# A change to a kernel

A Trainium2 kernel in raw Bass. Each change is traced through the code before it is run; then its result is given, and at the end why.

## The inputs

From the reference program:

~~~python
D_MODEL = 1024
BATCH = 1
SEQ = 256
DEPTH = 2
N_EVEN = (DEPTH + 1) // 2
N_ODD = DEPTH // 2
DN_ALPHA = (2.0 * DEPTH) ** 0.25
DN_BETA = (8.0 * DEPTH) ** -0.25
LN_EPS = 1e-5
NEG = -1e30
Q_BLOCK = 128
GM_WIDTH = D_MODEL // 2
GM_GROUPS = 4
GM_GROUP_DIM = GM_WIDTH // GM_GROUPS
GM_CHUNK = 128
MLA_HEADS = 8
MLA_NOPE = 64
MLA_ROPE = 32
MLA_V = 64
MLA_Q_RANK = D_MODEL // 4
MLA_KV_RANK = D_MODEL // 8
ROPE_BASE = 10000.0
AB_IN = 2 * GM_WIDTH + MLA_Q_RANK + MLA_KV_RANK + MLA_ROPE
AB_MIX = GM_WIDTH + MLA_HEADS * MLA_V
AB_SPLITS = (GM_WIDTH, 2 * GM_WIDTH, 2 * GM_WIDTH + MLA_Q_RANK,
             2 * GM_WIDTH + MLA_Q_RANK + MLA_KV_RANK)
NSA_HEADS = 16
NSA_GROUPS = 2
NSA_HPG = NSA_HEADS // NSA_GROUPS
NSA_DH = 64
NSA_CMP_LEN = 32
NSA_CMP_STRIDE = 16
NSA_CMP_HIDDEN = 256
NSA_SEL_LEN = 64
NSA_TOPK = 8
NSA_SEL_QBLOCK = 64
NSA_WINDOW = 512
NSA_BRANCHES = 3
NSA_KV = NSA_GROUPS * NSA_DH
C_MIX = NSA_HEADS * NSA_DH
NSA_FORCE = 1e4
MOE_GROUPS = 4
def setup_inputs(seed=0):
    out = dict(first_inputs(seed))
    for name, value in second_inputs(seed + 1).items():
        if name != "x":
            out[name + "_2"] = value
    return out
def setup_inputs(seed=0):
    import zlib
    import numpy as np
    out = dict(_drawn_inputs(seed))
    spreads = {}
    factors = {'ab_gm_ln_b': 7.038,
     'ab_mla_q_norm': 5.566,
     'ab_mla_kv_norm': 3.625,
     'c_cmp_pos': 3.972,
     'c_gate_b': 5.108,
     'moe_b_rg': 5.027,
     'moe_b_re': 5.488,
     'norm_mix_2': 7.652,
     'norm_ffn_2': 3.483,
     'attn_q_norm_2': 8.0,
     'attn_k_norm_2': 8.0,
     'moe_b_rg_2': 7.678,
     'moe_b_re_2': 6.547,
     'final_norm_2': 2.834}
    for name, (base, spread) in spreads.items():
        noise = np.random.default_rng([zlib.crc32(name.encode()), seed]).standard_normal(out[name].shape)
        drawn = base * np.exp(spread * noise) if base else spread * noise
        out[name] = __import__('jax').numpy.asarray(drawn.astype(out[name].dtype))
    for name, factor in factors.items():
        out[name] = (out[name] * factor).astype(out[name].dtype)
    return out
~~~

## The kernel

This version passes the check below. Parts that the changes do not touch are left out, as marked.

~~~python
from contextlib import ExitStack
import numpy as np
import concourse.bass as bass
from concourse import mybir
F32 = mybir.dt.float32
I32 = mybir.dt.int32
ALU = mybir.AluOpType
ACT = mybir.ActivationFunctionType
AX = mybir.AxisListType
P = 128
D = 1024
TOK = 256
TT = TOK // P
KC = D // P
# ... lines 15 to 17 left out
SLOT = 4096
# ... lines 19 to 22 left out
SIDE = P // CAP
# ... lines 24 to 32 left out
LN_EPS, RMS_EPS = 1e-5, 1e-6
CONSTS = 9
class Phase:
    def __init__(self, kind, layer, fn=0):
        self.kind, self.layer, self.fn = kind, layer, fn
        self.slot0 = 0
        self.moe = 0
        self.xt = 0
# ... lines 41 to 47 left out
def run_parts(fn, i):
    if fn == FN1:
        return [(i // 2, 2 * (i % 2), 0), (i // 2, 2 * (i % 2) + 1, 0)]
    half, w, pair = (i // 4, i // 2 % 2, i % 2) if i < 8 else ((i - 8) // 2, 2, i % 2)
# ... lines 52 to 54 left out
        self.slot, self.use, self.after = slot, use, after
def ring_places(plan):
    places = []
    last = {}
    uses = [0] * DEEP
    for ph in plan:
# ... lines 61 to 76 left out
def build_model(nc, a, out, plan):
    at = ring_places(plan)
    with ExitStack() as ctx:
        def sb(name, shape, dt=F32):
            return ctx.enter_context(nc.sbuf_tensor(name, shape, dt))
        def sem(name):
            return ctx.enter_context(nc.semaphore(name))
        ring = sb("ring", [P, RING, SLOT])
        X = sb("X", [P, TT, D])
        XT = sb("XT", [P, KC, TOK])
        HM = sb("HM", [P, TT, D])
        gain = sb("gain", [P, D])
        shift = sb("shift", [P, D])
# ... lines 90 to 96 stand in the diff
        work = sb("work", [P, 11248])
        wr = sb("wr", [P, KC, 4 + NE])
        br = sb("br", [4 + NE, 1])
        ident = sb("ident", [P, P])
        ones = sb("ones", [P, P])
        zeros = sb("zeros", [P, P])
        before = sb("before", [P, P])
# ... lines 104 to 107 left out
        stat = sb("stat", [P, 64])
# ... lines 109 to 111 left out
        acc = ctx.enter_context(nc.psum_tensor("acc", [P, TT, D], F32))
        pa = ctx.enter_context(nc.psum_tensor("pa", [P, 2, 512], F32))
        pb = ctx.enter_context(nc.psum_tensor("pb", [P, 2, 512], F32))
# ... lines 115 to 117 left out
        full = [sem(f"slot{i}_full") for i in range(DEEP)]
        freed = sem("slot_freed")
        h_ready = sem("h_ready")
        xt_ps = sem("xt_ps")
        xt_ready = sem("xt_ready")
# ... lines 123 to 129 left out
        var_ready = sem("var_ready")
# ... lines 131 to 136 left out
        S = {}
# ... lines 138 to 148 left out
        def slot(q):
            i = at[q].slot
            return ring[:, i, :] if i < RING else lent[i - RING]
        def slot_wait(eng, q):
            eng.wait_ge(full[at[q].slot], FILL * at[q].use)
# ... lines 154 to 160 left out
        def bc(v, shape):
            return v.to_broadcast(shape)
# ... lines 163 to 182 left out
        def input_wait(eng, ph, t=TT - 1):
# ... lines 184 to 188 left out
        def transpose_tensor(pe, src, ph=None):
# ... lines 190 to 199 left out
        def transpose_vector(dve, n, dst):
            dve.wait_ge(xt_ps, 2 * n + 2)
            nc.vector.tensor_copy(dst[:, :, P:TOK], by_chunk(pb)).then_inc(xt_ready, 1)
# ... lines 203 to 217 left out
        def pow_pool(pool, cols, eps=None):
            n = served.next()
            pool.wait_ge(var_ready, n)
            x = stat[:, cols]
            if eps is not None:
                nc.gpsimd.tensor_scalar(x, x, eps, None, ALU.add).then_inc(eps_added, 1)
                pool.wait_ge(eps_added, n)
            else:
                pool.sem_inc(eps_added, 1)
            nc.gpsimd.tensor_tensor(x, x, half[:, 0:cols.stop - cols.start], ALU.pow).then_inc(rstd_ready, 1)
        def tile_pows(pool, eps, between=None):
# ... lines 229 to 232 left out
        def rstd_wait(dve):
            dve.wait_ge(rstd_ready, awaited.next())
        def ln_vector(dve, ph, link, mixed=False):
# ... lines 236 to 254 left out
        def mod_of(i):
            return mod[:, i * D:(i + 1) * D]
        def square_scalar(act, x, col, to=junk, ready=var_ready):
# ... lines 258 to 260 left out
        def squares_scalar(act, first, to=junk):
# ... lines 262 to 372 left out
        def router_vector(dve, ph, link):
# ... lines 374 to 397 left out
            v.tensor_tensor(dif, l2, l1, ALU.subtract).then_inc(rexp_in, 1)
# ... lines 399 to 417 left out
            dve.sem_inc(extra_ready, 1)
        def whole_sync(sp, ph, g):
            names = moe_names(ph)
            for i in range(moe_slots(ph.fn)):
                q = ph.slot0 + g * moe_slots(ph.fn) + i
                if at[q].after is None and at[q].slot >= RING:
                    lent_wait(sp, ph, at[q].slot)
                w, j, half = run_parts(ph.fn, i)[0]
                src = names[w][g * SIDE + j:g * SIDE + j + 2].rearrange("j (h p r) f -> h p j (r f)", h=ph.fn // FN1, p=P)[half]
                slot_free(sp, q)
                sp.dma_start(slot(q).rearrange("p (j f) -> p j f", j=2), src).then_inc(full[at[q].slot], FILL)
        def lent_wait(sp, ph, i):
            mixer = plan[ph.i - 1]
            if i == DEEP - 1 and ph.fn == FN2:
# ... lines 432 to 440 stand in the diff
            n = moe_slots(ph.fn)
            n_down = ph.fn // P
            rows = SLOT // (2 * SIDE * ph.fn)
            for i in range(n):
                dst = slot_of(i)
                wait_free(i)
                if i < n - n_down:
                    for m, w in enumerate((gate, up)):
                        h = ph.fn // FN1
                        per = moe_slots(ph.fn) - n_down
                        src = w[ex].rearrange("j (h p c r) f -> h c p j (r f)", h=h, p=P, r=rows)[i * h // per, i % (per // h)]
                        sp.dma_start(dst[:, m * SLOT // 2:(m + 1) * SLOT // 2].rearrange("p (j f) -> p j f", j=SIDE), src).then_inc(fills(i), inc)
                else:
                    for m in range(2):
                        c = i - (n - n_down)
                        src = down[bass.ds(g * SIDE + m * 2, 2)].rearrange("j (h p c) f -> h c p j f", p=P, c=2)[c // 2, c % 2]
                        sp.dma_start(dst[:, m * SLOT // 2:(m + 1) * SLOT // 2].rearrange("p (j f) -> p j f", j=2), src).then_inc(fills(i), inc)
# ... lines 458 to 496 left out
        def round_tensor(pe, ph, r, t, wait_full, free, slot_of, whole=False):
# ... lines 498 to 624 left out
        def moe_other(eng, ph, body, last=False):
# ... lines 626 to 670 left out
        MODC = 6 * D // 512
# ... lines 672 to 676 left out
        c_mod = work[:, 9200:9200 + 2 * D]
        d_bank = acc[:, 0, 512:D]
        cond_ready, cond_silu = sem("cond_ready"), sem("cond_silu")
        part_copied, row_ps, row_copied, sel_ready = sem("part_copied"), sem("row_ps"), sem("row_copied"), sem("selectors_ready")
        work_free = sem("work_free")
        bias_loaded = sem("bias_loaded")
        rows_moved = [sem(f"rows_moved{i}") for i in range(2)]
        def rows_count(layer, n):
            done = 0
            for l in range(layer + 1):
                for m in range(n % 2, MODC if l < layer else n + 1, 2):
# ... lines 688 to 693 stand in the diff
            for n in range(MODC):
                q = ph.slot_mod + n
                dst = slot(q).rearrange("p (k c) -> p k c", k=KC)
                src = w[:, n * 512:(n + 1) * 512].rearrange("(k p) c -> p k c", p=P)
                slot_fill(sp, q, [(dst[:, 0:4, :], src[:, 0:4, :]), (dst[:, 4:8, :], src[:, 4:8, :])])
        def cond_vector(dve, layer):
            nc.vector.memset(d_cond, 0.0).then_inc(cond_ready, 1)
        def cond_scalar(act, ph, layer):
            act.wait_ge(cond_ready, layer + 1)
            nc.scalar.activation(d_cond[:, :, 0:2], raw[:, :].rearrange("p (c k) -> p k c", c=2), ACT.Silu).then_inc(cond_silu, 1)
        def between(block, ph, layer, early):
            def step(eng, i):
                n = early + i // 2
                if i % 2 and n < MODC:
                    block(eng, ph, layer, n, early)
            return step
        def block_tensor(pe, ph, layer, n, early):
            if n == 0:
                pe.wait_ge(cond_silu, layer + 1)
            else:
                pe.wait_ge(part_copied, MODC * layer + n)
            q = ph.slot_mod + n
            slot_wait(pe, q)
            w = slot(q).rearrange("p (k c) -> p k c", k=KC)
            for r in range(2):
                for j in range(SIDE):
                    k = SIDE * r + j
                    last = nc.tensor.matmul(d_bank[j * CAP:(j + 1) * CAP, :], d_cond[:, k, :], w[:, k, :], start=(r == 0), stop=(r == 1))
            last.then_inc(freed, 1)
        def block_scalar(act, ph, layer, n, early):
            act.wait_ge(freed, ph.slot_mod + n + 1)
            if n >= 2:
                act.wait_ge(rows_moved[n % 2], rows_count(layer, n - 2))
            nc.scalar.copy(d_part(n, early), d_bank).then_inc(part_copied, 1)
        def rows_pool(pool, layer, early):
            if layer:
                pool.wait_ge(row_ps, MODC + CTXC)
            pool.dma_start(mod_rows[64:64 + MODC, :], a["b_mod_2"][layer].rearrange("(n c) -> n c", c=512)).then_inc(bias_loaded, 16)
            for n in range(MODC):
                pool.wait_ge(part_copied, MODC * layer + n + 1)
                part = d_part(n, early)
                pool.dma_start(mod_rows[4 * n:4 * n + 4, :], part[0:P:CAP, :]).then_inc(rows_moved[n % 2], 16)
                if layer == 0 and n < CTXC:
                    pool.dma_start(mod_rows[48 + 4 * n:52 + 4 * n, :], part[1:P:CAP, :]).then_inc(rows_moved[n % 2], 16)
# ... lines 738 to 756 left out
        def mod_scalar(act, ph):
            act.wait_ge(work_free, ph.layer + 1)
            for lo, hi in ((0, N_SHIFT_SCALE), (N_SHIFT_SCALE, MODC + CTXC)):
                nc.scalar.copy(d_sel[:, lo:hi, :], bc(select[:, lo:hi].unsqueeze(2), [P, hi - lo, P])).then_inc(sel_ready, 1)
            if ph.layer == 0:
# ... lines 762 to 765 left out
                for t in range(TT):
                    nc.scalar.mul(g_cx[:, t, :], ctx_in[:, t, :], stat[:, 34 + t:35 + t]).then_inc(cx_normed, 1)
            for i, n in enumerate(mod_blocks(ph)):
# ... lines 769 to 771 left out
                dst = mod[:, n * 512:(n + 1) * 512] if n < MODC else c_mod[:, (n - MODC) * 512:(n - MODC + 1) * 512]
                nc.scalar.copy(dst, mod_bank(i)).then_inc(row_copied, 1)
# ... lines 774 to 777 left out
        def stream_sync(sp, w, q0, n, kk, width):
            for i in range(n):
                dst = slot(q0 + i)[:, 0:kk * width].rearrange("p (k c) -> p k c", k=kk)
                src = weights_of(w, slice(0, width), kk, i)
# ... lines 782 to 785 left out
        t_e = area.take(2, 2 * 512)
        t_m = area.take(2, 4)
        t_s = area.take(2, 4)
        s_done, s_masked, s_max, s_exp = sem("scores_done"), sem("scores_masked"), sem("scores_max"), sem("scores_exp")
        s_sumr, s_norm, s_pt, s_ptc, s_pv = sem("sum_inverse"), sem("weights_ready"), sem("weights_ps"), sem("weights_copied"), sem("values_done")
# ... lines 791 to 798 stand in the diff
            n0, n = ph.att0, ph.natt
            for i in range(n + 3):
                if i < n:
                    if i >= 2:
                        pe.wait_ge(s_exp, n0 + i - 1)
                    for dst, lhs, rhs in sp["scores"](i, s_banks(i)):
                        last = nc.tensor.matmul(dst, lhs, rhs, start=True, stop=True)
                    last.then_inc(s_done, 1)
                j = i - 2
                if 0 <= j < n:
                    pe.wait_ge(s_norm, n0 + j + 1)
                    if j >= 1:
                        pe.wait_ge(s_ptc, n0 + j)
                    for dst, src in sp["blocks"]:
                        last = nc.tensor.transpose(acc[:, 1, dst:dst + P], sp["e"][:, j % 2, src:src + P], ident[:, :])
                    last.then_inc(s_pt, 1)
                j = i - 3
                if j >= 0:
                    pe.wait_ge(s_ptc, n0 + j + 1)
                    done = j // sp["per_pair"]
                    if j % sp["per_pair"] == 0 and done:
                        pe.wait_ge(s_out, ph.out0 + ph.nout - n // sp["per_pair"] + done)
                    for dst, lhs, rhs, first, end in sp["values"](j, sp["pt"][:, j % 2, :]):
                        last = nc.tensor.matmul(dst, lhs, rhs, start=first, stop=end, skip_group_check=True)
                    last.then_inc(s_pv, 1)
                if sp["extra"]:
                    sp["extra"](pe, i)
        def att_scalar(act, ph, sp):
            n0, n = ph.att0, ph.natt
            w = len(sp["blocks"]) * P
            for i in range(n + 3):
                if i < n:
                    act.wait_ge(s_max, n0 + i + 1)
                    if i >= 2:
                        act.wait_ge(s_pt, n0 + i - 1)
                    flat = s_banks(i)[:, :, :].rearrange("p a c -> p (a c)")
                    for lo, k, width in sp["rows"]:
                        for u in range(2):
                            c = slice(u * 512 + lo, u * 512 + lo + width)
                            last = nc.scalar.activation(sp["e"][:, i % 2, c], flat[:, c], ACT.Exp, bias=t_m[:, i % 2, k + u:k + u + 1],
                                                        accum_out=t_s[:, i % 2, k + u:k + u + 1])
                    last.then_inc(s_exp, 1)
                j = i - 2
                if 0 <= j < n:
                    act.wait_ge(s_pt, n0 + j + 1)
                    if j >= 2:
                        act.wait_ge(s_pv, n0 + j - 1)
                    nc.scalar.copy(sp["pt"][:, j % 2, 0:w], acc[:, 1, 0:w]).then_inc(s_ptc, 1)
# ... lines 847 to 853 stand in the diff
            n0, n = ph.att0, ph.natt
            v = nc.vector
            for i in range(n + 1):
# ... lines 857 to 871 left out
                if j >= 0:
                    dve.wait_ge(s_exp, n0 + j + 1)
                    sums = t_s[:, j % 2, 0:2 * len(sp["rows"])]
                    v.reciprocal(sums, sums).then_inc(s_sumr, 1)
                    dve.wait_ge(s_sumr, n0 + j + 1)
                    if sp["gate"]:
                        sums = sums.rearrange("p (t u) -> p t u", u=2)
                        v.tensor_tensor(sums, sums, sp["gate"](j), ALU.mult).then_inc(s_gated, 1)
                        dve.wait_ge(s_gated, j + 1)
                    for lo, k, width in sp["rows"]:
# ... lines 882 to 887 stand in the diff
                for c in range(KC):
                    if t == 0 and c % 4 == 0:
                        slot_wait(pe, q0 + c // 4)
                    w = slot(q0 + c // 4).rearrange("p (k c) -> p k c", k=4)[:, c % 4, :]
                    for h in range(2):
                        last = nc.tensor.matmul(acc[:, t, h * 512:(h + 1) * 512], XT[:, c, t * P:(t + 1) * P], w[:, h * 512:(h + 1) * 512],
                                                start=(c == 0), stop=(c == KC - 1))
                    if c == 3 and t == 1:
                        last.then_inc(freed, 1)
                if t == 0:
                    last.then_inc(mix_done, 1)
            last.then_inc(freed, 1)
            pe.wait_ge(freed, q0 + 2)
            pe.sem_inc(mix_done, 1)
        NH, HD, NKV = 16, 64, 4
# ... lines 903 to 905 left out
        g_k = work[:, 0:2048].rearrange("p (t j u e) -> p t j u e", t=4, j=NKV, u=2)
        g_hct = area.take(KC, TOK)
        g_q = g_hct
        g_v = area.take(4, NKV * HD)
        g_tmp = area.take(D)
        area.at = 8480
        g_root = area.take(48)
        g_turn = area.take(TT, 2, 2, 2, HD // 2)
        g_rope = rope[:, :].rearrange("p (t s a e) -> p t s a e", t=TT, s=2, a=2)
# ... lines 915 to 1020 stand in the diff
                    for u in range(2):
# ... lines 1022 to 1080 stand in the diff
        f_copied = [sem(f"dft_copied{i}") for i in range(2)]
        def fourier_sync(sp, ph):
            stream_sync(sp, a["fourier_w_o_2"][0], ph.slot0, 2, 4, D)
        def ahead_pool(pool, ph):
            if plan[ph.i + 1].layer == 0:
                pool.wait_ge(phase_done, ph.i)
# ... lines 1087 to 1093 stand in the diff
            cx = stat[:, 34:34 + TT]
            nc.gpsimd.tensor_scalar(cx, cx, RMS_EPS, None, ALU.add).then_inc(cx_rstd, 1)
            pool.wait_ge(cx_rstd, 1)
            nc.gpsimd.tensor_tensor(cx, cx, half[:, 0:TT], ALU.pow).then_inc(cx_rstd, 1)
# ... lines 1098 to 1100 left out
        def fourier_tensor(pe, ph):
            input_wait(pe, ph)
            pe.wait_ge(f_loaded, 16)
# ... lines 1104 to 1120 left out
        def fourier_scalar(act, ph):
            for c in range(1, KC, 2):
# ... lines 1123 to 1125 left out
                nc.scalar.mul(f_a[:, c, TOK:], ps[:, TOK:], -1.0).then_inc(f_copied[1], 1)
            act.wait_ge(f_done, 1)
            nc.scalar.copy(XT[:, 0:4, :], acc[:, 0, :].rearrange("p (k c) -> p k c", c=TOK)).then_inc(s_out, 1)
# ... lines 1129 to 1142 left out
        NM, NOPE, ROPE, MV = 8, 64, 32, 64
        HQ = NOPE + ROPE
        GW = D // 2
        NGM = GW // P
# ... lines 1147 to 1193 left out
        def ab_spec():
            def scores(i, banks):
                for t in range(TT):
                    for u in range(2):
                        w = (t + 1) * P
                        yield banks[:, u, t * P:t * P + w], b_qt[:, 2 * i + u, t * P:(t + 1) * P], b_kt[:, 2 * i + u, 0:w]
            def values(i, weights):
                for t in range(TT):
                    for u in range(2):
# ... lines 1203 to 1209 stand in the diff
            stream_sync(sp, a["ab_w_o"][0], ph.slot0 + 4, 2, 4, D)
        def ab_pool(pool, ph):
            pool.wait_ge(consts, CONSTS)
            nc.gpsimd.memset(b_qt[HQ:P, :, :], 0.0).then_inc(pad_cleared, 1)
# ... lines 1214 to 1222 left out
        def ab_tensor(pe, ph):
            transpose_tensor(pe, X, ph)
            pe.wait_ge(xt_ready, 2 * (ph.xt + 1))
            for k in range(KC):
                q = ph.slot0 + k // 2
                if k % 2 == 0:
                    slot_wait(pe, q)
                w = slot(q)[:, 0:2 * AB_IN].rearrange("p (k c) -> p k c", k=2)[:, k % 2, :]
                fl = dict(start=(k == 0), stop=(k == KC - 1), skip_group_check=True)
# ... lines 1232 to 1234 left out
                for t in range(TT):
                    lat = XT[:, k, t * P:(t + 1) * P]
                    nc.tensor.matmul(acc[:, t, 0:GW], lat, w[:, GW:2 * GW], **fl)
                    last = nc.tensor.matmul(acc[:, t, 512:512 + LAT], lat, w[:, 2 * GW:AB_IN], **fl)
                if k % 2:
                    last.then_inc(freed, 1)
# ... lines 1241 to 1367 left out
            def rotate(dst1, dst2, x1, x2, cos, sin, u1, u2):
                link(v.tensor_tensor(u1, x1, sin, ALU.mult))
                link(v.tensor_tensor(u2, x2, sin, ALU.mult))
                link(v.tensor_tensor(dst1, x1, cos, ALU.mult))
                link(v.tensor_tensor(dst2, x2, cos, ALU.mult))
                link(v.tensor_tensor(dst1, dst1, u2, ALU.subtract))
                link(v.tensor_tensor(dst2, dst2, u1, ALU.add))
# ... lines 1375 to 1401 left out
        SH, SG, SD = 16, 2, 64
        CL, CS = 32, 16
        NB = TOK // CS - CL // CS + 1
# ... lines 1405 to 1407 left out
        CC = CL * SD // P
# ... lines 1409 to 1438 left out
        def nsa_spec(extra=None):
            def scores(i, banks):
                pair, br = i // 2, i % 2
# ... lines 1442 to 1446 left out
            def values(i, weights):
                pair, br = i // 2, i % 2
                g = 2 * pair // (SH // SG)
                dst = [acc[u * SD:(u + 1) * SD, 0, 0:TOK] for u in range(2)]
                if br == 0:
                    for u in range(2):
                        yield dst[u], n_vc[:, g, :], n_pct[:, 2 * pair + u, :], True, False
                for t in range(TT):
                    for u in range(2):
# ... lines 1456 to 1462 stand in the diff
            stream_sync(sp, a["c_w_in"][0], ph.slot0, 4, 2, C_IN)
            for i, w in enumerate((a["c_w_ck1"][0], a["c_w_cv1"][0])):
                stream_sync(sp, w, ph.slot0 + 4 + i, 1, CC, HID)
            w_mod_sync(sp, ph, 0)
            stream_sync(sp, a["c_w_o"][0], ph.slot_mod + MODC, 2, 4, D)
        def nsa_pool(pool, ph):
            pool.wait_ge(phase_done, ph.i)
            for dst, src in ((n_w2[:, 0, :, :], a["c_w_ck2"][0].rearrange("(c p) n -> p c n", p=P)),
# ... lines 1471 to 1477 stand in the diff
                pool.dma_start(dst, src).then_inc(small, 16)
            nc.gpsimd.memset(n_open, 1.0).then_inc(n_opened, 1)
            nc.gpsimd.memset(n_shut, 0.0).then_inc(n_opened, 1)
            pool.wait_ge(n_opened, 2)
# ... lines 1482 to 1491 left out
        def nsa_tensor(pe, ph):
            transpose_tensor(pe, X, ph)
            pe.wait_ge(xt_ready, 2 * (ph.xt + 1))
            def w_of(k):
                return slot(ph.slot0 + k // 2)[:, 0:2 * C_IN].rearrange("p (k c) -> p k c", k=2)[:, k % 2, :]
            for k in range(KC):
                if k % 2 == 0:
                    slot_wait(pe, ph.slot0 + k // 2)
# ... lines 1500 to 1708 left out
        def _(dve):
# ... lines 1710 to 1713 left out
            for ph in plan:
                if ph.kind == "moe":
# ... lines 1716 to 1718 left out
                    if ph.i + 1 < len(plan) and plan[ph.i + 1].kind == "mod":
                        dve.sem_inc(work_free, 1)
# ... lines 1721 to 1727 left out
                dve.sem_inc(phase_done, 1)
                if ph.i + 1 < len(plan) and ph.fn == FN1 and plan[ph.i + 1].kind == "mod":
                    dve.sem_inc(x_ready, TT)
            if final:
                dve.wait_ge(ln_loaded, 32 * (last_ph.ln + 2))
                for t in range(TT):
                    rstd_wait(dve)
                    nc.vector.scalar_tensor_tensor(X[:, t, :], X[:, t, :], stat[:, 32 + t:33 + t], gain[:, :], ALU.mult, ALU.mult).then_inc(result_ready, 1)
def make_plan(kinds):
    plan = []
    slot = 0
    moe = xt = h = ln = small = att = out_ = masked = rows = mix = x = 0
    for i, (kind, layer, fn) in enumerate(kinds):
        ph = Phase(kind, layer, fn)
        ph.i = i
        block1 = kind in ("ab", "nsa") or fn == FN1
        if not block1 and kind != "mod":
            h += 1
        ph.narrow = sum(q.fn == FN1 for q in plan)
        ph.slot0, ph.moe, ph.xt, ph.h, ph.ln, ph.att0, ph.out0, ph.masked0 = slot, moe, xt, h, ln, att, out_, masked
        ph.natt = {"ab": 4, "nsa": 16, "gqa": 16}.get(kind, 0)
        ph.slot_mod = slot + {"nsa": 6, "gqa": 4}.get(kind, 0)
        ph.rows0 = rows
        rows += {0: 16, 1: 12}[layer] if kind == "mod" else 0
        ph.nout = {"ab": 5, "nsa": 8, "gqa": 8, "fourier": 2}.get(kind, 0)
        small += 16 * {"ab": 0, "nsa": 9, "moe": 0, "gqa": 0, "fourier": 0, "mod": 0}[kind]
        ph.small = small
        slot += ph.slots()
        moe += kind == "moe"
        xt += {"mod": 0, "fourier": 0, "gqa": 2}.get(kind, 1)
        att += ph.natt
        out_ += ph.nout
        masked += ph.natt if kind in ("ab", "nsa") else 0
        ln += kind not in ("mod", "gqa")
        ph.lnh = h
        h += block1
        ph.mix = mix
# ... lines 1765 to 1767 left out
        ph.x0 = x
# ... lines 1769 to 1816 left out
~~~

## The check

Each version is built for the chip and then run in the instruction-level simulator with its race detector on. The run must end, and the outputs must be finite and agree with the reference within bounds. A version can fail by a data race, a semaphore race, a deadlock, NaN or inf, wrong values, a read of memory that it has not written, or a refusal by the build. The simulator fills memory that was never written with NaN and refuses most reads of bytes that still belong to an earlier tile. The race detector takes semaphore waits and drains, with what follows from them, as order. Queue order serves between TensorE's matmuls and transposes, except in the row-tile case below; on another engine it does not order a compute instruction's write after an earlier compute instruction's read, whatever the distance. It also counts as data races, when nothing orders them, two engines on one PSUM bank and 32-partition quadrant, reads included; two matmuls from different row tiles of one tiling mode into one bank and quadrant; and two Pool instructions in which different Q7 cores both read or both write the same 16 partitions, the cores being counted from each operand's start partition. A wait on an engine's compute instruction covers its earlier compute instructions. Most reads of SBUF or PSUM bytes last written under another tensor's name are refused, padding included.

## Change 1, to the kernel above

~~~diff
--- before.py
+++ after.py
@@ -90,7 +90,7 @@
         mod = sb("mod", [P, 6 * D])
         mod_rows = sb("mod_rows", [P, 512])
         select = sb("select", [P, 16])
-        early = sb("early", [P, D])
+        early_rows = sb("early", [P, D])
         raw = sb("raw", [P, 2 * KC])
         rope = sb("rope", [P, TT * 64])
         hgain = sb("hgain", [P, 2, 64])
@@ -432,9 +432,9 @@
                 sp.wait_ge(h_ready, TT * ph.h)
             else:
                 sp.wait_ge(s_out, mixer.out0 + mixer.nout)
-                if mixer.kind in ("nsa", "gqa"):
+                if mixer.kind == "nsa":
                     for n in (MODC - 2, MODC - 1):
-                        sp.wait_ge(rows_moved[n % 2], rows_count(mixer.kind == "gqa", n))
+                        sp.wait_ge(rows_moved[n % 2], rows_count(0, n))
         def round_sync(sp, ph, g, wait_free, fills, slot_of, inc):
             gate, up, down = moe_names(ph)
             ex = bass.ds(g * SIDE, SIDE)
@@ -688,6 +688,8 @@
                     done += 32 if l == 0 and m < CTXC else 16
             return done
         def d_part(n, early):
+            if early is None:
+                return early_rows[:, n % 2 * 512:(n % 2 + 1) * 512]
             return work[:, 5120 + n % 2 * 512:5632 + n % 2 * 512] if n >= early else XT[:, 2 * (n % 2):2 * (n % 2) + 2, :].rearrange("p k c -> p (k c)")
         def w_mod_sync(sp, ph, layer):
             w = a["w_mod_2"][layer]
@@ -791,8 +793,8 @@
         s_gated, s_out = sem("gated_inverse"), sem("heads_copied")
         def s_banks(i):
             return (pa, pb)[i % 2]
-        CAUSAL = dict(e=t_e, rows=[(0, 0, P), (P, 2, TOK)], blocks=[(0, 0), (P, P), (2 * P, 512), (3 * P, 512 + P), (512, TOK), (512 + P, 512 + TOK)])
-        WHOLE = dict(e=HM, rows=[(0, 0, 512)], blocks=[(b * P, b * P) for b in range(8)])
+        CAUSAL = dict(e=t_e, extra_vector=None, rows=[(0, 0, P), (P, 2, TOK)], blocks=[(0, 0), (P, P), (2 * P, 512), (3 * P, 512 + P), (512, TOK), (512 + P, 512 + TOK)])
+        WHOLE = dict(e=t_e, rows=[(0, 0, 512)], blocks=[(b * P, b * P) for b in range(8)])
         def pair_rows(v, lo, w):
             return v.rearrange("p (u c) -> p u c", u=2)[:, :, lo:lo + w]
         def att_tensor(pe, ph, sp):
@@ -847,7 +849,8 @@
                 j = i - 3
                 if j >= 0 and j % sp["per_pair"] == sp["per_pair"] - 1:
                     act.wait_ge(s_pv, n0 + j + 1)
-                    nc.scalar.copy(sp["out"][:, j // sp["per_pair"], :], acc[:, 0, 0:TOK]).then_inc(s_out, 1)
+                    to, heads = sp["out"](j // sp["per_pair"])
+                    nc.scalar.copy(to, heads).then_inc(s_out, 1)
                 if sp["extra"]:
                     sp["extra"](act, i)
         def att_vector(dve, ph, sp):
@@ -882,6 +885,8 @@
                         x = pair_rows(sp["e"][:, j % 2, :], lo, width)
                         last = v.tensor_tensor(x, x, bc(t_s[:, j % 2, k:k + 2].unsqueeze(2), [P, 2, width]), ALU.mult)
                     last.then_inc(s_norm, 1)
+                if sp["extra_vector"]:
+                    sp["extra_vector"](dve, i)
         def out_tensor(pe, ph, q0):
             pe.wait_ge(s_out, ph.out0 + ph.nout)
             for t in range(TT):
@@ -915,106 +920,142 @@
         g_kt = work[:, 9200:11248].rearrange("p (j t) -> p j t", j=NKV)
         cx_loaded, cx_var, cx_rstd, cx_normed = sem("context_loaded"), sem("context_squares"), sem("context_rstd"), sem("context_normed")
         cx_ready, q_copied = sem("context_ready"), sem("q_copied")
-        g_sq = [g_tmp, XT[:, 4:8, :].rearrange("p k c -> p (k c)")]
-        q_squared = sem("queries_squared")
-        qk_var, qk_root = sem("qk_squares"), sem("qk_roots")
-        qk_ready, qkt_ps, qkt_copied = sem("qk_ready"), sem("qkt_ps"), sem("qkt_copied")
-        G_EARLY = 3
-        def gqa_spec(extra=None):
+        g_sq = [shift[:, :], t_e[:, 0, :]]
+        kv_done, q_done, q_squared = sem("keys_values_done"), sem("queries_done"), sem("queries_squared")
+        k_ready, kt_ps, kt_copied = sem("keys_ready"), sem("keys_t_ps"), sem("keys_t_copied")
+        q_ready, qt_ps, qt_copied = sem("queries_ready"), sem("queries_t_ps"), sem("queries_t_copied")
+        PAIRS = NH // 2
+        def gqa_spec(extra=None, extra_vector=None):
             def scores(i, banks):
-                pair, t = i // TT, i % TT
+                t, pair = i // PAIRS, i % PAIRS
                 for u in range(2):
                     r = slice(u * HD, (u + 1) * HD)
                     yield banks[:, u, :], g_q[r, pair, t * P:(t + 1) * P], g_kt[r, 2 * pair // (NH // NKV), :]
             def values(i, weights):
-                pair, t = i // TT, i % TT
-                j = 2 * pair // (NH // NKV)
+                j = 2 * (i % PAIRS) // (NH // NKV)
                 for b in range(4):
                     for u in range(2):
-                        yield (acc[u * HD:(u + 1) * HD, 0, t * P:(t + 1) * P], g_v[:, b, j * HD:(j + 1) * HD],
+                        yield (acc[u * HD:(u + 1) * HD, 0, i % 2 * P:(i % 2 + 1) * P], g_v[:, b, j * HD:(j + 1) * HD],
                                weights[:, (4 * u + b) * P:(4 * u + b + 1) * P], b == 0, b == 3)
-            return dict(WHOLE, scores=scores, values=values, masked=False, gate=None, per_pair=TT, extra=extra, out=XT,
-                        pt=work[:, 0:2048].rearrange("p (a c) -> p a c", a=2))
+            def out(n):
+                t, pair = 2 * n // PAIRS, 2 * n % PAIRS
+                return XT[:, pair:pair + 2, t * P:(t + 1) * P], acc[:, 0, 0:TOK].rearrange("p (n c) -> p n c", c=P)
+            return dict(WHOLE, scores=scores, values=values, masked=False, gate=None, per_pair=2, extra=extra, extra_vector=extra_vector,
+                        out=out, pt=work[:, 0:2048].rearrange("p (a c) -> p a c", a=2))
+        BLOCK_AT = {i: n for n, i in enumerate([1, 2, 3, 4, *range(7, MODC + 3)])}
+        TURN_AT = {5: 0, 6: 1}
+        def second_heads(h):
+            return acc[:, 0, 512:D].rearrange("p (k c) -> p k c", c=P), g_q[:, 4 * h:4 * h + 4, P:TOK]
         def gqa_sync(sp, ph):
             stream_sync(sp, a["attn_w_qkv_2"][0], ph.slot0, 4, 2, D + 2 * NKV * HD)
             w_mod_sync(sp, ph, 1)
             stream_sync(sp, a["attn_w_o_2"][0], ph.slot_mod + MODC, 2, 4, D)
         def gqa_pool(pool, ph):
             tile_pows(pool, RMS_EPS)
-            rows_pool(pool, 1, G_EARLY)
+            pow_pool(pool, slice(32, 48))
+            for t in range(TT):
+                pow_pool(pool, slice(16 * t, 16 * t + 16))
+            rows_pool(pool, 1, None)
             next_router_pool(pool, ph)
         def gqa_tensor(pe, ph):
+            def w_of(k):
+                return slot(ph.slot0 + k // 2)[:, 0:3072].rearrange("p (k c) -> p k c", k=2)[:, k % 2, :]
             transpose_tensor(pe, HM, ph)
+            pe.wait_ge(xt_ready, 2 * (ph.xt + 1))
+            for k in range(KC):
+                if k % 2 == 0:
+                    slot_wait(pe, ph.slot0 + k // 2)
+                for t in range(TT):
+                    last = nc.tensor.matmul(acc[:, 0, t * 512:(t + 1) * 512], XT[:, k, t * P:(t + 1) * P], w_of(k)[:, D:D + 512],
+                                            start=(k == 0), stop=(k == KC - 1))
+            last.then_inc(kv_done, 1)
             pe.wait_ge(cx_ready, 1)
-            pe.wait_ge(xt_ready, 2 * (ph.xt + 1))
             transpose_tensor(pe, g_cx)
             pe.wait_ge(xt_ready, 2 * (ph.xt + 2))
             for k in range(KC):
-                q = ph.slot0 + k // 2
-                if k % 2 == 0:
-                    slot_wait(pe, q)
-                w = slot(q)[:, 0:3072].rearrange("p (k c) -> p k c", k=2)[:, k % 2, :]
                 for t in range(TT):
-                    fl = dict(start=(k == 0), stop=(k == KC - 1))
-                    lat = XT[:, k, t * P:(t + 1) * P]
-                    for h in range(2):
-                        nc.tensor.matmul(acc[:, t, h * 512:(h + 1) * 512], lat, w[:, h * 512:(h + 1) * 512], **fl)
-                    nc.tensor.matmul(pa[:, t, :], lat, w[:, D:D + 512], **fl)
-                    last = nc.tensor.matmul(pb[:, t, :], g_hct[:, k, t * P:(t + 1) * P], w[:, D:D + 512], **fl)
-                if k % 2:
-                    last.then_inc(freed, 1)
-            pe.wait_ge(q_copied, TT)
-            for n in range(G_EARLY):
-                block_tensor(pe, ph, 1, n, G_EARLY)
-            pe.wait_ge(part_copied, MODC + G_EARLY)
-            for t in range(TT):
-                pe.wait_ge(qk_ready, t + 1)
-                for c in range(KC):
-                    last = nc.tensor.transpose(acc[:, c // 4, (c % 4) * TOK + t * P:(c % 4) * TOK + (t + 1) * P],
-                                               HM[:, t, c * P:(c + 1) * P], ident[:, :])
-            pe.wait_ge(qk_ready, TT + 1)
+                    last = nc.tensor.matmul(pa[:, t, :], g_hct[:, k, t * P:(t + 1) * P], w_of(k)[:, D:D + 512],
+                                            start=(k == 0), stop=(k == KC - 1))
+            last.then_inc(kv_done, 1)
+            for k in range(KC):
+                for h in range(2):
+                    last = nc.tensor.matmul(acc[:, 1, h * 512:(h + 1) * 512], XT[:, k, 0:P], w_of(k)[:, h * 512:(h + 1) * 512],
+                                            start=(k == 0), stop=(k == KC - 1))
+            last.then_inc(q_done, 1)
+            pe.wait_ge(k_ready, 1)
             for j in range(NKV):
                 for t in range(4):
                     last = nc.tensor.transpose((pa, pb)[j // 2][:, j % 2, t * P:(t + 1) * P],
                                                work[:, (t * NKV + j) * P:(t * NKV + j + 1) * P], ident[:, :])
-            last.then_inc(qkt_ps, 1)
-            pe.wait_ge(qkt_copied, 2)
-            att_tensor(pe, ph, gqa_spec(between(block_tensor, ph, 1, G_EARLY)))
+            last.then_inc(kt_ps, 1)
+            for k in range(KC):
+                for h in range(2):
+                    last = nc.tensor.matmul(acc[:, 0, h * 512:(h + 1) * 512], XT[:, k, P:TOK], w_of(k)[:, h * 512:(h + 1) * 512],
+                                            start=(k == 0), stop=(k == KC - 1))
+                if k % 2:
+                    last.then_inc(freed, 1)
+            pe.wait_ge(q_ready, 1)
+            for c in range(KC):
+                last = nc.tensor.transpose(acc[:, 1, c * P:(c + 1) * P], HM[:, 0, c * P:(c + 1) * P], ident[:, :])
+            last.then_inc(qt_ps, 1)
+            pe.wait_ge(kt_copied, 2)
+            pe.wait_ge(qt_copied, 2)
+            pe.wait_ge(q_copied, TT)
+            def extra(pe, i):
+                if i in BLOCK_AT:
+                    if i == 7:
+                        pe.wait_ge(qt_copied, 4)
+                    block_tensor(pe, ph, 1, BLOCK_AT[i], None)
+                if i in TURN_AT:
+                    h = TURN_AT[i]
+                    if h == 0:
+                        pe.wait_ge(part_copied, MODC + 4)
+                        pe.wait_ge(q_ready, 2)
+                    else:
+                        pe.wait_ge(qt_copied, 3)
+                    for c in range(4):
+                        last = nc.tensor.transpose(second_heads(h)[0][:, c, :], HM[:, 1, (4 * h + c) * P:(4 * h + c + 1) * P], ident[:, :])
+                    last.then_inc(qt_ps, 1)
+            att_tensor(pe, ph, gqa_spec(extra))
             out_tensor(pe, ph, ph.slot_mod + MODC)
         def gqa_scalar(act, ph):
             transpose_scalar(act, ph.xt, XT)
             transpose_scalar(act, ph.xt + 1, g_hct)
             cond_scalar(act, ph, 1)
+            act.wait_ge(q_done, 1)
+            nc.scalar.activation(g_sq[0], acc[:, 1, :], ACT.Square).then_inc(q_squared, 1)
+            nc.scalar.copy(HM[:, 0, :], acc[:, 1, :]).then_inc(q_copied, 1)
+            act.wait_ge(kt_ps, 1)
+            nc.scalar.copy(g_kt[:, 0:2, :], pa[:, :, :]).then_inc(kt_copied, 1)
+            nc.scalar.copy(g_kt[:, 2:4, :], pb[:, :, :]).then_inc(kt_copied, 1)
             act.wait_ge(freed, ph.slot0 + 4)
-            for t in range(TT):
-                nc.scalar.activation(g_sq[t], acc[:, t, :], ACT.Square).then_inc(q_squared, 1)
-                nc.scalar.copy(HM[:, t, :], acc[:, t, :]).then_inc(q_copied, 1)
-            for n in range(G_EARLY):
-                block_scalar(act, ph, 1, n, G_EARLY)
-                if n == 0:
-                    act.wait_ge(qk_var, 1)
-                    nc.scalar.activation(g_root, stat[:, 0:48], ACT.Sqrt).then_inc(qk_root, 1)
-            for n in (G_EARLY - 2, G_EARLY - 1):
-                act.wait_ge(rows_moved[n % 2], rows_count(1, n))
-            act.wait_ge(qkt_ps, 1)
-            nc.scalar.mul(g_q[:, 0:4, :], acc[:, 0, :].rearrange("p (k c) -> p k c", c=TOK), HD ** -0.5)
-            nc.scalar.copy(g_kt[:, 0:2, :], pa[:, :, :]).then_inc(qkt_copied, 1)
-            att_scalar(act, ph, gqa_spec(between(block_scalar, ph, 1, G_EARLY)))
+            nc.scalar.activation(g_sq[1], acc[:, 0, :], ACT.Square).then_inc(q_squared, 1)
+            nc.scalar.copy(HM[:, 1, :], acc[:, 0, :]).then_inc(q_copied, 1)
+            act.wait_ge(qt_ps, 1)
+            nc.scalar.mul(g_q[:, 0:4, 0:P], acc[:, 1, 0:512].rearrange("p (k c) -> p k c", c=P), HD ** -0.5).then_inc(qt_copied, 1)
+            def extra(act, i):
+                if i in BLOCK_AT:
+                    block_scalar(act, ph, 1, BLOCK_AT[i], None)
+                if i in TURN_AT:
+                    turned, to = second_heads(TURN_AT[i])
+                    act.wait_ge(qt_ps, 2 + TURN_AT[i])
+                    nc.scalar.mul(to, turned, HD ** -0.5).then_inc(qt_copied, 1)
+            att_scalar(act, ph, gqa_spec(extra))
         def gqa_vector(dve, ph, link):
             v = nc.vector
             cond_vector(dve, 1)
             dve.wait_ge(small, ph.small)
             dve.wait_ge(row_copied, ph.rows0 - MODC + N_SHIFT_SCALE)
-            link(v.scalar_tensor_tensor(shift[:, :], mod_of(1), 1.0, early[:, :], ALU.add, ALU.mult))
-            link(v.scalar_tensor_tensor(c_mod[:, D:], c_mod[:, D:], 1.0, early[:, :], ALU.add, ALU.mult))
+            link(v.scalar_tensor_tensor(shift[:, :], mod_of(1), 1.0, early_rows[:, :], ALU.add, ALU.mult))
+            link(v.scalar_tensor_tensor(c_mod[:, D:], c_mod[:, D:], 1.0, early_rows[:, :], ALU.add, ALU.mult))
             for t in range(TT):
                 modulate_vector(dve, link, 0, t, TT * (ph.h - 1) + t + 1)
+            transpose_vector(dve, ph.xt, XT)
             dve.wait_ge(cx_normed, TT)
             for t in range(TT):
                 link(v.tensor_tensor(g_cx[:, t, :], g_cx[:, t, :], c_mod[:, D:], ALU.mult))
                 link(v.tensor_tensor(g_cx[:, t, :], g_cx[:, t, :], c_mod[:, 0:D], ALU.add))
             dve.sem_inc(cx_ready, 1)
-            transpose_vector(dve, ph.xt, XT)
             transpose_vector(dve, ph.xt + 1, g_hct)
             for w in range(2):
                 for c in range(2):
@@ -1022,59 +1063,69 @@
                         g = hgain[:, w, :].rearrange("p (a u e) -> p a u e", a=2, u=2)[:, :, u, :]
                         link(v.tensor_tensor(g_turn[:, :, w, c, u, :].rearrange("p t (a e) -> p t a e", a=2), g_rope[:, :, c, :, :],
                                              bc(g.unsqueeze(1), [P, TT, 2, 16]), ALU.mult))
-            dve.wait_ge(freed, ph.slot0 + 4)
-            for i, bank in enumerate((pa, pb)):
+            for i, bank in enumerate((acc[:, 0, :].rearrange("p (t c) -> p t c", t=TT), pa)):
+                dve.wait_ge(kv_done, i + 1)
+                link(v.tensor_copy(g_k[:, 2 * i:2 * i + 2, :, 0, :], bank[:, :, 0:256].rearrange("p t (j e) -> p t j e", j=NKV)))
                 link(v.tensor_copy(g_v[:, 2 * i:2 * i + 2, :], bank[:, :, 256:512]))
-                link(v.tensor_copy(g_k[:, 2 * i:2 * i + 2, :, 0, :], bank[:, :, 0:256].rearrange("p t (j e) -> p t j e", j=NKV)))
             keys = work[:, 0:2048].rearrange("p (n u e) -> p n u e", u=2, e=HD)[:, :, 0, :]
-            for t in range(TT):
-                dve.wait_ge(q_squared, t + 1)
-                link(v.tensor_reduce(stat[:, 16 * t:16 * t + 16], g_sq[t].rearrange("p (h e) -> p h e", e=HD), AX.X, ALU.add))
-            sq = g_sq[0].rearrange("p (h e) -> p h e", e=HD)
+            sq = g_tmp.rearrange("p (h e) -> p h e", e=HD)
             link(v.tensor_tensor(sq, keys, keys, ALU.mult))
             link(v.tensor_reduce(stat[:, 32:48], sq, AX.X, ALU.add))
-            link(v.tensor_scalar(stat[:, 0:48], stat[:, 0:48], 1.0 / HD, RMS_EPS, ALU.mult, ALU.add))
-            dve.sem_inc(qk_var, 1)
-            dve.wait_ge(qk_root, 1)
-            rs, x = g_root, stat[:, 0:48]
-            link(v.reciprocal(rs, rs))
-            link(v.tensor_tensor(x, x, rs, ALU.mult))
-            link(v.tensor_tensor(x, x, rs, ALU.mult))
-            link(v.tensor_scalar(x, x, -0.5, 1.5, ALU.mult, ALU.add))
-            link(v.tensor_tensor(x, x, rs, ALU.mult))
-            def rotate(x, t, w):
+            v.tensor_scalar(stat[:, 32:48], stat[:, 32:48], 1.0 / HD, RMS_EPS, ALU.mult, ALU.add).then_inc(var_ready, 1)
+            def rotate(x, t, w, parts=(0, 1, 2)):
                 n = x.shape[1]
                 x5 = x.rearrange("p h (a u e) -> p h a u e", a=2, u=2)
                 x1, x2 = x5[:, :, :, 0, :], x5[:, :, :, 1, :]
                 turn = [[bc(g_turn[:, t, w, c, u, :].rearrange("p (a e) -> p a e", a=2).unsqueeze(1), [P, n, 2, 16]) for u in range(2)] for c in range(2)]
                 u1, u2 = (g_tmp[:, o:o + 32 * n].rearrange("p (h a e) -> p h a e", h=n, a=2) for o in (0, 512))
-                link(v.tensor_tensor(u1, x1, turn[1][0], ALU.mult))
-                link(v.tensor_tensor(u2, x2, turn[1][1], ALU.mult))
-                link(v.tensor_tensor(x1, x1, turn[0][0], ALU.mult))
-                link(v.tensor_tensor(x2, x2, turn[0][1], ALU.mult))
-                link(v.tensor_tensor(x1, x1, u2, ALU.subtract))
-                link(v.tensor_tensor(x2, x2, u1, ALU.add))
-            for t in range(TT):
-                dve.wait_ge(q_copied, t + 1)
-                x = HM[:, t, :].rearrange("p (h e) -> p h e", e=HD)
-                link(v.tensor_tensor(x, x, bc(stat[:, 16 * t:16 * t + 16].unsqueeze(2), [P, 16, HD]), ALU.mult))
-                rotate(x, t, 0)
-                dve.sem_inc(qk_ready, 1)
+                if 0 in parts:
+                    link(v.tensor_tensor(u1, x1, turn[1][0], ALU.mult))
+                    link(v.tensor_tensor(u2, x2, turn[1][1], ALU.mult))
+                if 1 in parts:
+                    link(v.tensor_tensor(x1, x1, turn[0][0], ALU.mult))
+                    link(v.tensor_tensor(x2, x2, turn[0][1], ALU.mult))
+                if 2 in parts:
+                    link(v.tensor_tensor(x1, x1, u2, ALU.subtract))
+                    link(v.tensor_tensor(x2, x2, u1, ALU.add))
+            rstd_wait(dve)
             link(v.tensor_tensor(keys, keys, bc(stat[:, 32:48].unsqueeze(2), [P, 16, HD]), ALU.mult))
             for t in range(TT):
                 rotate(keys[:, t * NKV:(t + 1) * NKV, :], t, 1)
             own = keys[:, TT * NKV:, :]
             link(v.tensor_tensor(own, own, bc(hgain[:, 1, :].unsqueeze(1), [P, TT * NKV, HD]), ALU.mult))
-            link(v.tensor_copy(work[:, 0:2048].rearrange("p (n u e) -> p n u e", u=2, e=HD)[:, :, 1, :], keys))
-            dve.sem_inc(qk_ready, 1)
-            dve.wait_ge(qkt_ps, 1)
-            v.tensor_scalar(g_q[:, 4:8, :], acc[:, 1, :].rearrange("p (k c) -> p k c", c=TOK), HD ** -0.5, None, ALU.mult)
-            v.tensor_copy(g_kt[:, 2:4, :], pb[:, :, :]).then_inc(qkt_copied, 1)
-            att_vector(dve, ph, gqa_spec())
+            v.tensor_copy(work[:, 0:2048].rearrange("p (n u e) -> p n u e", u=2, e=HD)[:, :, 1, :], keys).then_inc(k_ready, 1)
+            def spread(t):
+                dve.wait_ge(q_squared, t + 1)
+                cols = stat[:, 16 * t:16 * t + 16]
+                link(v.tensor_reduce(cols, g_sq[t].rearrange("p (h e) -> p h e", e=HD), AX.X, ALU.add))
+                v.tensor_scalar(cols, cols, 1.0 / HD, RMS_EPS, ALU.mult, ALU.add).then_inc(var_ready, 1)
+            def heads(t):
+                return HM[:, t, :].rearrange("p (h e) -> p h e", e=HD)
+            def scale(t):
+                return v.tensor_tensor(heads(t), heads(t), bc(stat[:, 16 * t:16 * t + 16].unsqueeze(2), [P, 16, HD]), ALU.mult)
+            spread(0)
+            rstd_wait(dve)
+            dve.wait_ge(q_copied, 1)
+            link(scale(0))
+            rotate(heads(0), 0, 0)
+            dve.sem_inc(q_ready, 1)
+            spread(1)
+            dve.wait_ge(qt_ps, 1)
+            v.tensor_scalar(g_q[:, 4:8, 0:P], acc[:, 1, 512:D].rearrange("p (k c) -> p k c", c=P), HD ** -0.5, None, ALU.mult).then_inc(qt_copied, 1)
+            def extra(dve, i):
+                if i == 0:
+                    rstd_wait(dve)
+                    dve.wait_ge(q_copied, TT)
+                    link(scale(1))
+                elif i <= 3:
+                    rotate(heads(1), 1, 0, (i - 1,))
+                    if i == 3:
+                        dve.sem_inc(q_ready, 1)
+            att_vector(dve, ph, gqa_spec(extra_vector=extra))
             mixed_vector(dve, ph, link)
         GD = D // 4
         area = Area(work)
-        f_tab = early[:, :].rearrange("p (t s n) -> p t s n", t=TT, s=2)
+        f_tab = early_rows[:, :].rearrange("p (t s n) -> p t s n", t=TT, s=2)
         f_a = area.take(KC, 2 * TOK)
         f_loaded = sem("dft_tables_loaded")
         f_ps, f_done = sem("dft_ps"), sem("dft_done")
@@ -1087,7 +1138,9 @@
                 pool.dma_start(ctx_in, a["ctx_2"][0].rearrange("(t p) d -> p t d", p=P)).then_inc(cx_loaded, 16)
             else:
                 pool.wait_ge(cx_ready, 1)
-                pool.dma_start(early[:, :].rearrange("p (t n) -> p t n", t=TT), a["dft"].rearrange("(t p) n -> p t n", p=P)).then_inc(f_loaded, 16)
+                for n in (MODC - 2, MODC - 1):
+                    pool.wait_ge(rows_moved[n % 2], rows_count(1, n))
+                pool.dma_start(early_rows[:, :].rearrange("p (t n) -> p t n", t=TT), a["dft"].rearrange("(t p) n -> p t n", p=P)).then_inc(f_loaded, 16)
                 gain_pool(pool, plan[ph.i + 2].ln, a["norm_mix_2"][1])
         def context_pow(pool):
             pool.wait_ge(cx_var, TT)
@@ -1203,7 +1256,7 @@
                         w = TOK - t * P
                         yield (acc[u * MV:(u + 1) * MV, 0, t * P:TOK], b_vals[:, t, (2 * i + u) * MV:(2 * i + u + 1) * MV],
                                weights[:, t * 512 + u * w:t * 512 + (u + 1) * w], t == 0, t == 1)
-            return dict(CAUSAL, scores=scores, values=values, masked=True, gate=None, per_pair=1, extra=None, out=XT[:, NGM:KC, :],
+            return dict(CAUSAL, scores=scores, values=values, masked=True, gate=None, per_pair=1, extra=None, out=lambda n: (XT[:, NGM + n, :], acc[:, 0, 0:TOK]),
                         pt=work[:, 4096:6144].rearrange("p (a c) -> p a c", a=2))
         def ab_sync(sp, ph):
             stream_sync(sp, a["ab_w_in"][0], ph.slot0, 4, 2, AB_IN)
@@ -1456,7 +1509,7 @@
                         w = TOK - t * P
                         yield (dst[u][:, t * P:TOK], n_v[:, t, br * 2 * P + g * SD:br * 2 * P + (g + 1) * SD],
                                weights[:, t * 512 + u * w:t * 512 + (u + 1) * w], False, br == 1 and t == 1)
-            return dict(CAUSAL, scores=scores, values=values, masked=True, per_pair=2, extra=extra, out=XT,
+            return dict(CAUSAL, scores=scores, values=values, masked=True, per_pair=2, extra=extra, out=lambda n: (XT[:, n, :], acc[:, 0, 0:TOK]),
                         pt=work[:, 9200:11248].rearrange("p (a c) -> p a c", a=2),
                         gate=lambda i: n_gate[:, :, (i % 2 + 1) * SH + i // 2 * 2:(i % 2 + 1) * SH + i // 2 * 2 + 2])
         def nsa_sync(sp, ph):
@@ -1471,7 +1524,7 @@
                              (n_w2[:, 1, :, :], a["c_w_cv2"][0].rearrange("(c p) n -> p c n", p=P)),
                              (n_pos, a["cmp_pos_cols"]), (n_gb, a["c_gate_b"][0].partition_broadcast(P))):
                 pool.dma_start(dst, src).then_inc(small, 16)
-            for dst, src in ((raw[:, :], a["cond"]), (early[:, :], a["norm_mix_2"][0].partition_broadcast(P)),
+            for dst, src in ((raw[:, :], a["cond"]), (early_rows[:, :], a["norm_mix_2"][0].partition_broadcast(P)),
                              (rope[:, :].rearrange("p (t e) -> p t e", t=TT), a["rope_axes"].rearrange("(t p) e -> p t e", p=P)),
                              (hgain[:, 0, :], a["attn_q_norm_2"][0].partition_broadcast(P)),
                              (hgain[:, 1, :], a["attn_k_norm_2"][0].partition_broadcast(P))):
~~~

### Trace

1. The hunks in order.
- `early` becomes `early_rows`; the tensor name stays "early".
- `lent_wait` drops the `rows_moved` waits for gqa.
- `d_part(n, None)` gives `early_rows[:, 0:512]` or `[:, 512:1024]`.
- `CAUSAL` gains `extra_vector`; `WHOLE` moves `e` from `HM` to `t_e`.
- `att_scalar` takes `(to, heads)` from `sp["out"]`.
- `att_vector` calls `extra_vector`.
- gqa is rewritten. Latent K/V go to `acc[:, 0]`, context K/V to `pa`, tile-0 queries to `acc[:, 1]`, tile-1 queries to `acc[:, 0]`. Tile-1 transposes go through `acc[:, 0, 512:D]` during attention. `g_sq` is `[shift, t_e[:, 0, :]]`, the norms use `pow_pool`, and `kv_done`, `q_done`, `k_ready`, `kt_*`, `q_ready`, `qt_*` are new.
- The fourier names change; `ahead_pool` waits on `rows_moved`.
- ab and nsa get `out` lambdas; the nsa load is renamed.

2. Banks. A row of `acc` is 1024 fp32, two banks. Call them A0 = `acc[:, 0, 0:512]`, A1 = `acc[:, 0, 512:D]` (also `d_bank`), A2 and A3 = `acc[:, 1]`. The Trainium skill, "PSUM — Partial Sum Buffer", states that two engines on one bank and quadrant collide even when both only read. Each new matmul writes 512 columns or fewer within one bank, and each K group owns its bank.

3. K/V projections. Does anything overwrite them before they are read? `kv_done` reaches 1 after A0/A1 and 2 after `pa`. VectorE waits `kv_done` i+1, copies with `link`, and later raises `k_ready`. TensorE runs `pe.wait_ge(k_ready, 1)` before the key transposes into `pa`/`pb` and before the tile-1 queries into A0/A1. The `pa` matmuls follow `xt_ready >= 2 * (ph.xt + 2)`, which covers the copies of the context transposes. The context transposes lose their own wait, but `xt_ready >= 2 * (ph.xt + 1)` stands earlier on TensorE. That wait closes it.

4. Tile-0 queries in A2/A3. ScalarE waits `q_done` 1, squares into `shift`, and copies to `HM[:, 0]` (`q_copied` 1). The writes to `shift` and `HM[:, 0]` follow `q_done`, which follows `cx_ready`, raised after VectorE's modulation. The body of `modulate_vector` is left out. VectorE waits `q_copied` 1, scales, rotates with `link`, and raises `q_ready` 1. TensorE waits `q_ready` 1 before it transposes into A2/A3, so ScalarE's reads are over. After `qt_ps` 1, ScalarE reads A2 and VectorE reads A3, which are different banks. `qt_copied` reaches 2, and TensorE waits for it before attention writes `acc[:, 1]`.

5. Key copies. ScalarE reads `pa`, then `pb`, after `kt_ps` 1, and `pe.wait_ge(kt_copied, 2)` precedes the first scores. `pt` is `work[:, 0:2048]`, rewritten only after `s_pt`, which follows the key transposes on TensorE.

6. `freed` count. Of the projection loops, only the tile-1 query loop increments it, at k = 1, 3, 5, 7: four, as before. `act.wait_ge(freed, ph.slot0 + 4)` therefore means the tile-1 queries are complete. ScalarE squares into `t_e[:, 0, :]` and copies to `HM[:, 1]` (`q_copied` 2). TensorE waits `q_copied >= TT` before attention, so A0 and A1 are free for values and blocks.

7. `t_e[:, 0, :]` holds squares and then exponentials. Is the first Exp ordered after VectorE's read? `spread(1)` waits `q_squared` 2 and does `link(v.tensor_reduce(...))`. Exp at i = 0 waits `s_max` n0+1, which VectorE raises inside `att_vector`, after that linked reduce; the producing lines are left out. `t_e` has 1024 columns per half, and `WHOLE` uses 0:1024. The offsets from `area.take` are left out, so overlap with `g_q`, `g_v` or `g_tmp` cannot be summed.

8. Pow counts. Pool adds three `pow_pool` calls: 32:48, 0:16, 16:32. VectorE raises `var_ready` three times in that order and calls `rstd_wait` three times. With `eps` None, Pool does `sem_inc(eps_added, 1)`, keeping that count aligned. Each call reads `half[:, 0:16]`. The printed users of the passing code take at most `TT` columns. The declaration and fill of `half` are in left-out lines, so its width is not known. A width below 16 would stop the build. The diff does not touch `half`, while `pow_pool` itself is written for any width.

9. A1 schedule. `BLOCK_AT` is {1:0, 2:1, 3:2, 4:3, 7:4, …, 14:11}, since `range(7, 15)` gives eight entries: twelve blocks, MODC = 12.
- i = 1: n = 0 waits `cond_silu` 2.
- i = 2 to 4: waits `part_copied` 13, 14, 15.
- i = 5: waits `part_copied` 16 (block 3 copied) and `q_ready` 2, transposes, `qt_ps` 2. ScalarE waits 2, reads A1, `qt_copied` 3.
- i = 6: TensorE waits 3, transposes, `qt_ps` 3. ScalarE brings `qt_copied` to 4.
- i = 7: TensorE waits 4, then block 4 waits `part_copied` 16, already met.
- i = 14: n = 11 waits 23.
Each handover of A1 has a wait. Values write only A0, and the output copy reads only A0.

10. `qt_copied` has two producers. Can the value 2 be met by the wrong pair? The third increment needs `qt_ps` 2, issued after TensorE's wait for 2. Only the first two can meet that wait.

11. Tile-1 queries. The first use is scores i = 8 (t = 1, pair 0), after `qt_copied` 4 at i = 7. VectorE's `extra` runs `scale(1)` at i = 0, rotate parts 0, 1, 2 at i = 1, 2, 3, then `q_ready` 2. `u1`/`u2` in `g_tmp` must survive between trips; the printed attention lines do not touch `g_tmp`. Is there a cycle? VectorE's trip 3 needs scores 3 and Exp 2, which TensorE and ScalarE supply before TensorE's trip 5. `rstd_wait` at i = 0 is served before `rows_pool` on Pool. No cycle forms.

12. Output indexing. j = 0 and 1 are pairs 0 and 1 of tile 0, in columns 0:128 and 128:256. `out(0)` writes `XT[:, 0:2, 0:P]`. n = 4 gives t = 1, pair 0; n = 7 gives t = 1, pairs 6:8. In A0, the `start` of j odd clears bits only after j even's group has ended, and data stays. The KV head `2 * pair // 4` agrees in scores and values. The wait at j = 2 is `s_out >= out0 + 8 - 8 + 1`. `XT` is last read by the tile-1 matmuls, long before. Eight copies match `nout` = 8.

13. `early_rows` as staging. ScalarE first writes it at i = 1, after `freed >= slot_mod + 1`, which descends from `cx_ready`, raised after VectorE's two linked reads. Reuse at n ≥ 2 waits `rows_moved`. For n = 0 and 1 the previous staging was elsewhere. All accesses use the one name "early". The DFT load now waits `rows_count(1, 10)` and `rows_count(1, 11)`. The dropped `lent_wait` waits guarded `work` staging, which gqa no longer uses. The dropped ScalarE waits guarded `XT` staging, which gqa no longer uses either.

14. `block_scalar` waits `freed >= slot_mod + n + 1`, with `slot_mod = slot0 + 4`. Blocks increment in order after the four projection increments, so the count holds.

15. Weighing. No printed line yields a fault. The open points lie in left-out lines: the width of `half` (a refusal at build) and the placement of `t_e` within `work` (a race or wrong values). The riskiest new access is A1, shared by the modulation blocks and the tile-1 transposes. It is closed by `pe.wait_ge(part_copied, MODC + 4)`, `pe.wait_ge(qt_copied, 3)` and `pe.wait_ge(qt_copied, 4)`. The version is expected to pass.

Verdict before the run: it passes the check (chance of passing: 66 in 100).

### Result

The version passed the check. It also gave the right result on a Trainium2 chip.

## Why change 1 passed

A near version failed with a data race:

~~~text
PsumBankConflict: PSUM bank conflict (core 0): PE WRITE(acc) and the earlier Activation READ(acc) both use PSUM bank 0, partitions 0-31, and nothing orders them: the earlier instruction is Activation instruction #263 and engine PE is only synchronized with Activation instructions through #262.
Prior Instruction I-9326 : ACT TensorCopy wait:S[values_done]>=21 out=[dt.float32@XT_set:[[2048, 128], [1, 128]]] in=[dt.float32@acc_set:[[2048, 128], [1, 128]]]  update:S[heads_copied]++1
[cut]
~~~

From that version to this one (the hunks that bear on the fault; one other is left out):

~~~diff
--- before.py
+++ after.py
@@ -794,6 +794,6 @@
         def s_banks(i):
             return (pa, pb)[i % 2]
-        CAUSAL = dict(e=t_e, places=1, extra_vector=None, rows=[(0, 0, P), (P, 2, TOK)], blocks=[(0, 0), (P, P), (2 * P, 512), (3 * P, 512 + P), (512, TOK), (512 + P, 512 + TOK)])
-        WHOLE = dict(e=t_e, places=2, rows=[(0, 0, 512)], blocks=[(b * P, b * P) for b in range(8)])
+        CAUSAL = dict(e=t_e, extra_vector=None, rows=[(0, 0, P), (P, 2, TOK)], blocks=[(0, 0), (P, P), (2 * P, 512), (3 * P, 512 + P), (512, TOK), (512 + P, 512 + TOK)])
+        WHOLE = dict(e=t_e, rows=[(0, 0, 512)], blocks=[(b * P, b * P) for b in range(8)])
         def pair_rows(v, lo, w):
             return v.rearrange("p (u c) -> p u c", u=2)[:, :, lo:lo + w]
@@ -819,6 +819,6 @@
                     pe.wait_ge(s_ptc, n0 + j + 1)
                     done = j // sp["per_pair"]
-                    if j % sp["per_pair"] == 0 and done >= sp["places"]:
-                        pe.wait_ge(s_out, ph.out0 + ph.nout - n // sp["per_pair"] + done - sp["places"] + 1)
+                    if j % sp["per_pair"] == 0 and done:
+                        pe.wait_ge(s_out, ph.out0 + ph.nout - n // sp["per_pair"] + done)
                     for dst, lhs, rhs, first, end in sp["values"](j, sp["pt"][:, j % 2, :]):
                         last = nc.tensor.matmul(dst, lhs, rhs, start=first, stop=end, skip_group_check=True)
@@ -939,7 +939,7 @@
                                weights[:, (4 * u + b) * P:(4 * u + b + 1) * P], b == 0, b == 3)
             def out(n):
-                t, pair = n // PAIRS, n % PAIRS
-                return XT[:, pair, t * P:(t + 1) * P], acc[:, 0, n % 2 * P:(n % 2 + 1) * P]
-            return dict(WHOLE, scores=scores, values=values, masked=False, gate=None, per_pair=1, extra=extra, extra_vector=extra_vector,
+                t, pair = 2 * n // PAIRS, 2 * n % PAIRS
+                return XT[:, pair:pair + 2, t * P:(t + 1) * P], acc[:, 0, 0:TOK].rearrange("p (n c) -> p n c", c=P)
+            return dict(WHOLE, scores=scores, values=values, masked=False, gate=None, per_pair=2, extra=extra, extra_vector=extra_vector,
                         out=out, pt=work[:, 0:2048].rearrange("p (a c) -> p a c", a=2))
         BLOCK_AT = {i: n for n, i in enumerate([1, 2, 3, 4, *range(7, MODC + 3)])}
~~~

The weak place is PSUM bank 0. `values` writes `acc[u * HD:(u + 1) * HD, 0, i % 2 * P:(i % 2 + 1) * P]`, so even and odd trips share that bank, which ScalarE reads for `heads_copied`. The check and the Trainium skill, "PSUM — Partial Sum Buffer", agree on the rule: two engines on one bank and quadrant collide even at different addresses.

With `per_pair=2`, ScalarE copies `acc[:, 0, 0:TOK]` only after the odd trip's `s_pv`. TensorE starts the next even trip behind `pe.wait_ge(s_out, ph.out0 + ph.nout - n // sp["per_pair"] + done)`, which is `out0 + 1` at j = 2 and `out0 + 7` at j = 14.

The near version had `per_pair=1` and `places=2`, using the two halves as a double buffer. Its message shows a 128-column copy waiting on `values_done` >= 21, likely j = 0 with `att0` = 4 + 16. At j = 1, `done >= sp["places"]` is false, so TensorE skips the `s_out` wait. The unnamed write is likely `values(1)` into columns 128:256. It is ordered only through #262, likely the `s_ptc` copy just ahead of #263. The same `values` lines stand in the passing version, protected by the paired copy and that wait.

The trace in hindsight. Step 12 decided it, with the wait `s_out >= out0 + 8 - 8 + 1` at j = 2. It placed both column halves in A0, but it did not say that an odd trip is safe without a wait of its own because the copy follows it. Step 15 ranked A1 as riskiest, while the near version broke on A0.

Steps 4, 7, 8 and 11 rested on left-out lines: `modulate_vector`, the `s_max` producer and the `area.take` offsets, `half`, and the unprinted lines of `att_vector`. The pass settles that `half` serves 16 columns and that `t_e` and `g_tmp` overlap nothing live without order.

To carry over. When a change alternates matmul outputs between column ranges of one PSUM tensor, check whether the ranges lie in the same 2 KiB bank and quadrant. If they do, every write must be ordered, by its own wait or an earlier one, after the other engine's last read of that bank, not only of the same columns.
